# A change to a kernel

A Trainium2 kernel in Tile for eight cores. Each change is traced through the code before it is run; then its result is given, and at the end why.

## The inputs

From the reference program:

~~~python
D_MODEL = 1024
BATCH = 1
SEQ = 1024
DEPTH = 1
CHUNK = 64
N_MEM = 256
MIX_WIDTH = D_MODEL
N_GROUPS = 4
GROUP_WIDTH = MIX_WIDTH // N_GROUPS
HEAD_DIM = 64
N_HEADS_A = GROUP_WIDTH // HEAD_DIM
N_HEADS_C = GROUP_WIDTH // HEAD_DIM
N_HEADS_D = GROUP_WIDTH // HEAD_DIM
CONV_WIDTH_A = 4
POOL_WINDOWS = (2, 4, 8, 16)
POOL_GROUP = GROUP_WIDTH // len(POOL_WINDOWS)
LORA_DECAY = 64
LORA_ICLR = 64
Q_BLOCK = 128
N_MEM_HEADS = 4
MEM_HEAD_DIM = D_MODEL // N_MEM_HEADS
NORM_EPS = 1e-6
GN_EPS = 64e-5
MLSTM_F_BIAS = (3.0, 6.0)
FOX_F_BIAS = (1.0, 4.0)
IN_OFFSETS = {name: sum(s for _, s in IN_LAYOUT[:i]) for i, (name, _) in enumerate(IN_LAYOUT)}
IN_SPLITS = tuple(IN_OFFSETS[name] for name, _ in IN_LAYOUT[1:])
N_IN = sum(s for _, s in IN_LAYOUT)
MU_WIDTH = 3 * GROUP_WIDTH + LORA_DECAY + LORA_ICLR
MU_SPLITS = (GROUP_WIDTH, 2 * GROUP_WIDTH, 3 * GROUP_WIDTH, 3 * GROUP_WIDTH + LORA_DECAY)
kernel_name = "hybrid_parallel_group_streaming_encoder"
~~~

The reference program's inputs, by name, type and shape, before any split over the cores:

~~~text
x: bfloat16 [1, 1024, 1024]
mem: bfloat16 [1, 256, 1024]
pre_norm_g: bfloat16 [1, 1024]
post_norm_g: bfloat16 [1, 1024]
w_in: bfloat16 [1, 1024, 3724]
b_in: bfloat16 [1, 3724]
conv_a: bfloat16 [1, 4, 512]
norm_a_g: bfloat16 [1, 256]
pool_w: bfloat16 [1, 4, 64, 64]
pool_scale: bfloat16 [1, 256]
shift_mu_c: bfloat16 [1, 896]
decay_w0: bfloat16 [1, 256]
decay_w2: bfloat16 [1, 64, 256]
iclr_a0: bfloat16 [1, 256]
iclr_a2: bfloat16 [1, 64, 256]
key_k: bfloat16 [1, 256]
key_a: bfloat16 [1, 256]
bonus_u: bfloat16 [1, 256]
gn_c_g: bfloat16 [1, 256]
gn_c_b: bfloat16 [1, 256]
qk_norm_d: bfloat16 [1, 2, 64]
w_out: bfloat16 [1, 1024, 1024]
mem_norm_g: bfloat16 [1024]
xattn_pre_g: bfloat16 [1, 1024]
xattn_post_g: bfloat16 [1, 1024]
xattn_wq: bfloat16 [1, 1024, 1024]
xattn_wkv: bfloat16 [1, 1024, 2048]
xattn_wo: bfloat16 [1, 1024, 1024]
~~~

## The kernel

This version passes the check below. Parts that the changes do not touch are left out, as marked.

~~~python
import math
from contextlib import ExitStack
import ml_dtypes
import numpy as np
import concourse.bass as bass
from concourse import mybir
AF = mybir.ActivationFunctionType
OP = mybir.AluOpType
AX = mybir.AxisListType
f32 = mybir.dt.float32
bf = mybir.dt.bfloat16
NEG = -1e30
CL = -80.0
REF = 38.8
HEADS = ("core_a", "core_b")
ALL = [list(range(8))]
A_Q, A_K, A_V, A_I, A_F, A_Z = 0, 256, 512, 768, 772, 776
B_X, B_Z = 1032, 1288
C_R, C_K, C_V, C_W, C_A, C_Z = 1544, 1800, 2056, 2312, 2376, 2440
D_Q, D_K, D_V, D_F, D_Z = 2696, 2952, 3208, 3464, 3468
def input_shard_spec():
    h1 = (None, HEADS)
    return {
        "norm_a_g": h1, "pool_scale": h1, "decay_w0": h1, "iclr_a0": h1, "key_k": h1, "key_a": h1,
        "bonus_u": h1, "gn_c_g": h1, "gn_c_b": h1,
        "pool_w": (None, HEADS, None, None),
        "decay_w2": (None, None, HEADS), "iclr_a2": (None, None, HEADS),
        "xattn_wq": (None, None, HEADS), "xattn_wo": (None, HEADS, None),
        "mem": (None, "hbm", None),
    }
def _const_table():
    i = np.arange(128)
    r, c = i[:, None], i[None, :]
    blk = (r // 16) == (c // 16)
    cols = {}
    cols["ident"] = (r == c).astype(np.float32)
    cols["sublk"] = ((r < c) & blk).astype(np.float32)
    cols["ui"] = (r <= c).astype(np.float32)
    cols["su"] = (r < c).astype(np.float32)
    cols["ui2"] = cols["ui"]
    cols["md"] = ((r > c) & blk).astype(np.float32)
    cols["mo"] = ((r > c) & ~blk).astype(np.float32)
    cols["mbst"] = np.where(r > c, NEG, 0.0)
    cols["mbts"] = np.where(c > r, NEG, 0.0)
    cols["bones"] = ((r // 64) == (c // 64)).astype(np.float32)
    off, parts, o = {}, [], 0
    for k, v in cols.items():
        off[k] = (o, v.shape[1])
        o += v.shape[1]
        parts.append(v)
    return np.concatenate(parts, 1).astype(ml_dtypes.bfloat16), off
def _core_table():
    out = np.zeros((8, 128, 4 * 128 + 4), np.float32)
    t = np.arange(128)
    for pid in range(8):
        g, par = pid // 2, pid % 2
        win = (2, 4, 8, 16)[g]
        d = t[None, :] - t[:, None]
        main = ((d >= 0) & (d < win)) / float(win) - (d == 0)
        cnt = np.minimum(t + 1, win)[None, :]
        first = ((d >= 0) & (d < win)) / cnt - (d == 0)
        dp = d + 128
        prev = ((dp >= 0) & (dp < win)) / float(win)
        out[pid, :, 0:128] = main if par else first
        out[pid, :, 128:256] = main
        out[pid, :, 256:384] = prev * par
        out[pid, :, 384:512] = prev
        out[pid, :, 512] = par
        out[pid, :, 513] = NEG * (1 - par)
    return out.astype(ml_dtypes.bfloat16)
def kernel(tc, ins, outs):
    nc = tc.nc
    es = ExitStack()
    with es:
        es.enter_context(nc.allow_low_precision(reason="bf16 activations"))
        _body(tc, nc, ins, outs, es)
def _body(tc, nc, ins, outs, es):
    V, S, G, T = nc.vector, nc.scalar, nc.gpsimd, nc.tensor
    sp = es.enter_context(tc.sbuf_pool(name="sb", bufs=1))
    pp = es.enter_context(tc.psum_pool(name="ps", bufs=1))
    share = {
        "ev": ("x", 1), "x_my": ("xr", 1), "xr": ("xr", 1), "xh": ("WKa", 1), "WKa": ("WKa", 1), "h1": ("j2", 1), "rb": ("cqt", 1), "Wout": ("x", 1), "hT": ("hT", 1), "P2": ("hT", 1), "oall": ("hT", 1),
        "W3": ("W3", 1), "row": ("W3", 1), "crow": ("wqT", 1), "tail": ("W3", 1), "wqT": ("wqT", 1), "x1": ("wqT", 1), "Wt": ("Wt", 1), "gg": ("Wt", 1),
        "Wc": ("Wc", 1), "MS": ("Wc", 1), "Wa": ("Wa", 1), "zth": ("Wa", 1), "Wd": ("Wd", 1), "yT": ("Wd", 1),
        "dtmp": ("dtmp", 1), "yt": ("dtmp", 1), "U": ("U", 1), "zz": ("U", 1), "cat": ("dkl", 1), "dkl": ("dkl", 1), "cqt": ("cqt", 1), "dql": ("cqt", 1),
    }
    for n in ("X1", "D2", "D2T", "X2", "D4", "D4T", "R0", "X3", "D8", "X4", "E_", "ET", "R1", "E2", "E2T", "R2", "E4T", "R3"):
        share[n] = ("lv", 9)
    for n in ("cau", "cqu", "dku", "dks", "dkr", "dqu", "dqs", "dqr"):
        share[n] = ("t1", 4)
    for n in ("sqa", "sqc", "bng", "twt"):
        share[n] = ("t2", 2)
    def sb(name, shape, dt=bf):
        if name in share:
            return sp.tile(list(shape), dt, name=name, tag=share[name][0], bufs=share[name][1])
        return sp.tile(list(shape), dt, name=name)
    nbufs = {"c": 3, "ad": 2, "m": 2}
    cnt = [0]
    def ps(tag, dt=f32, cols=None):
        cnt[0] += 1
        return pp.tile([128, cols or (512 if dt == f32 else 1024)], dt, name=f"ps{cnt[0]}", tag=tag, bufs=nbufs[tag])
    def act(out, in_, func, **kw):
        return S.activation(out=out, in_=in_, func=func, **kw)
    def sigmoid(out, u, t):
        act(t, u, AF.Exp, scale=-1.0)
        act(t, t, AF.Ln, bias=cst[0:t.shape[0], 4:5])
        act(out, t, AF.Exp, scale=-1.0)
    S.preload_act_table_set("natural_log_exp_and_others")
    pid = nc.partition_id()
    hd = pid // 2
    par = pid % 2
    ctab_np, coff = _const_table()
    ctab_d = nc.inline_tensor(ctab_np, name="ctab")
    ptab_d = nc.inline_tensor(_core_table(), name="ptab")
    rowsA = sb("rowsA", [24, 128])
    S.dma_start(out=rowsA[0:8, :], in_=ins["pre_norm_g"][0].rearrange("(k p) -> k p", p=128))
    S.dma_start(out=rowsA[8:16, :], in_=ins["mem_norm_g"].rearrange("(k p) -> k p", p=128))
    S.dma_start(out=rowsA[16:24, :], in_=ins["xattn_pre_g"][0].rearrange("(k p) -> k p", p=128))
    xin = ins["x"]
    ct = sb("ct", list(ctab_np.shape))
    ctd = nc.sync.dma_start(out=ct[:], in_=ctab_d[:, :])
    RB, RMU, RS, RQK, RG = 0, 3724, 4620, 4940, 5068
    row = sb("row", [1, 5324])
    crow = sb("crow", [1, 2048])
    S.dma_start(out=row[:, RB:RMU], in_=ins["b_in"][:, :])
    S.dma_start(out=row[:, RMU:RS], in_=ins["shift_mu_c"][:, :])
    for i, n in enumerate(("decay_w0", "iclr_a0", "key_k", "key_a", "bonus_u")):
        G.dma_start(out=row[:, RS + 64 * i:RS + 64 * i + 64], in_=ins[n][:, :])
        if i == 0:
            G.dma_start(out=crow[:], in_=ins["conv_a"][0].rearrange("(o t) c -> o (t c)", o=1))
            G.dma_start(out=row[:, RQK:RG], in_=ins["qk_norm_d"][0].rearrange("(o g) c -> o (g c)", o=1))
    for i, n in enumerate(("norm_a_g", "pool_scale", "gn_c_g", "gn_c_b")):
        G.dma_start(out=row[:, RG + 64 * i:RG + 64 * i + 64], in_=ins[n][:, :])
    poolw = sb("poolw", [64, 64])
    G.dma_start(out=poolw[:], in_=ins["pool_w"][0, 0])
    xh = sb("xh", [128, 4 * 1024 + 8 * 514])
    xall = xh[:, 0:4096].rearrange("p (b d) -> p b d", b=4)
    hR = xh[:, 4096:4096 + 8 * 514].rearrange("p (k t) -> p k t", k=8)
    x8 = sb("x8", [8, 128])
    for b in range(4, 8):
        xd = nc.sync.dma_start(out=xall[:, b - 4, :], in_=xin[0, bass.ds(par * 512 + (b - 4) * 128, 128), :])
        if b == 5:
            nc.sync.dma_start(out=x8[:], in_=xin[0, bass.ds((1 - par) * 512 + 511, 1), :].rearrange("o (k p) -> (o k) p", p=128))
    after_x = []
    def C(name):
        o, n = coff[name]
        return ct[:, o:o + n]
    win = ins["w_in"][0].rearrange("(k p) c -> p k c", p=128)
    Wc = sb("Wc", [128, 8, 5, 64])
    def wload(dst, base):
        nc.sync.dma_start(out=dst, in_=win[:, :, bass.ds(hd * 64 + base, 64)])
    wload(Wc[:, :, 1, :], C_K)
    pt = sb("pt", [128, 516])
    nc.sync.dma_start(out=pt[:], in_=ptab_d[bass.ds(pid, 1)].rearrange("o p c -> (o p) c"))
    wad = nc.sync.dma_start(out=Wc[:, :, 3:5, :], in_=win[:, :, C_W:C_W + 128].rearrange("p k (g c) -> p k g c", c=64))
    after_x.append(wad)
    for d in after_x:
        tc.add_manual_dep(d.ins, xd.ins.name, mybir.DependencyInfo(mybir.DependencyClass.NoSync, mybir.DependencyReason.DATA), reason="x first")
    w2bd = sb("w2bd", [128, 2, 128])
    V.memset(w2bd[:], 0.0)
    w2d = [nc.sync.dma_start(out=w2bd[0:64, j, 0:64], in_=ins[n][0]) for j, n in enumerate(("decay_w2", "iclr_a2"))]
    for d in w2d:
        tc.add_manual_dep(d.ins, wad.ins.name, mybir.DependencyInfo(mybir.DependencyClass.NoSync, mybir.DependencyReason.DATA), reason="x first")
    wload(Wc[:, :, 0, :], C_R)
    wload(Wc[:, :, 2, :], C_V)
    NT = 460
    Wt = sb("Wt", [128, 8, NT])
    wload(Wt[:, :, 12:76], A_V)
    wload(Wt[:, :, 76:140], D_V)
    tcols = [(A_V, 12), (D_V, 76), (B_X, 140), (A_Z, 204), (D_Z, 268), (B_Z, 332), (C_Z, 396)]
    ident = C("ident")
    identf = sb("identf", [128, 128], f32)
    V.tensor_copy(out=identf[:], in_=ident)
    prm_ps = ps("m", bf)
    T.transpose(prm_ps[:, 0:24], rowsA[:], ident[0:24, 0:24])
    prm = sb("prm", [128, 56], f32)
    V.tensor_copy(out=prm[:, 32:56], in_=prm_ps[:, 0:24])
    wz = sb("wz", [128, 128])
    V.memset(wz[:], 0.0)
    wps = pp.tile([128, 512], f32, name="wps", tag="w", bufs=1)
    def warm(n):
        for _ in range(n):
            T.matmul(wps[:], lhsT=wz[:], rhs=wz[:].unsqueeze(1).to_broadcast([128, 4, 128]), start=True, stop=True)
    warm(8)
    onesr = sb("onesr", [1, 128])
    V.memset(onesr[:], 1.0)
    Bt = sb("Bt", [128, NT])
    gb = sb("gb", [128, 4, 64])
    reset = sb("reset", [128, 256])
    V.memset(reset[:], 1.0)
    V.memset(reset[:, 0:1], 0.0)
    V.memset(reset[:, 128:129], 0.0)
    bmk = sb("bmk", [8, 4, 128])
    V.tensor_copy(out=bmk[:], in_=ident[0:8, 4:8].unsqueeze(2).to_broadcast([8, 4, 128]))
    def pc(i):
        return prm[:, i:i + 1]
    cst = sb("cst", [128, 8], f32)
    for i, v in enumerate((REF, -REF, 1e-6, 15 * math.log(2.0), 1.0)):
        V.memset(cst[:, i:i + 1], v)
    sqj = sb("sqj", [128, 1024])
    ones8 = sb("ones8", [8, 8], f32)
    V.memset(ones8[:], 1.0)
    ss = sb("ss", [128, 10], f32)
    rstd = sb("rstd", [128, 9], f32)
    hT = sb("hT", [128, 8, 1024])
    def ld(out, in_):
        nc.sync.dma_start(out=out, in_=in_)
    def wl(dst, base):
        ld(dst, win[:, :, bass.ds(hd * 64 + base, 64)])
    Wd = sb("Wd", [128, 8, 2, 64])
    Wa = sb("Wa", [128, 8, 2, 64])
# ... lines 212 to 239 left out
    def xraw(b, tag):
        q = ps(tag, bf)
        for k in range(8):
            T.transpose(q[:, k * 128:(k + 1) * 128], xall[:, b - 4, k * 128:(k + 1) * 128], ident)
        act(sqj[:], xall[:, b - 4, :], AF.Square, accum_out=ss[:, b:b + 1])
        V.tensor_tensor(out=hR[:, :, 1 + (b - 4) * 128:1 + (b - 3) * 128], in0=q[:].rearrange("p (k t) -> p k t", k=8), in1=prmb[:].unsqueeze(2).to_broadcast([128, 8, 128]), op=OP.mult)
# ... lines 246 to 248 left out
    prs = ps("m")
    def prow(i, src):
        T.matmul(prs[0:64, i:i + 1], lhsT=src, rhs=onesr[:, 0:1], start=True, stop=True)
    def dyn(base):
        return row[:, bass.ds(hd * 64 + base, 64)]
# ... lines 254 to 320 left out
    ev2 = ev[:].rearrange("p r k t -> p r (k t)")
    with tc.collective(replica_groups=ALL, shared_outs=[ev2], sems=1) as cc:
        (recv,) = cc.sems
        inc = cc.remote_dma_broadcast_einops(ev2, h1[:].rearrange("p k t -> p (k t)"), remote_sem=recv, repeat="R p f -> S p R f")
        cc.wait_inc(recv, inc, acquire=[ev2])
    evh = ev[:].rearrange("p (j s) k t -> p s j k t", s=2)
    def half(h, k0, k1, t0, t1):
        return evh[:, bass.ds(h, 1), :, k0:k1, t0:t1]
# ... lines 329 to 332 left out
    xr = sb("xr", [128, 1024])
    for hf in range(2):
        ld(out=xr[hf * 64:hf * 64 + 64, :], in_=xin[0, bass.ds(pid * 64 + 512 * hf, 64), :])
    Wout = sb("Wout", [128, 2, 4, 1024])
    for p in range(2):
        for hf in range(2):
            g = ((0, 3), (1, 2))[p][hf]
            ld(out=Wout[hf * 64:hf * 64 + 64, p], in_=ins["w_out"][0, g * 256:(g + 1) * 256, :].rearrange("(h c) n -> c h n", c=64))
    pg = sb("pg", [128, 2, 1024])
    for i, n in enumerate(("post_norm_g", "xattn_post_g")):
        ld(out=pg[:, i, :], in_=ins[n][0:1, :].to_broadcast([128, 1024]))
    U = sb("U", [128, 5, 257])
    Sh = sb("Sh", [128, 5, 256])
    dtmp = sb("dtmp", [128, 5, 256])
    for gi, g in enumerate((1, 3, 4, 0, 2)):
        cg = ps("c")
        for k in range(8):
            for hf in range(2):
                T.matmul(cg[hf * 64:hf * 64 + 64, 0:257], lhsT=Wc[:, k, g, :], rhs=hR[:, k, 256 * hf:256 * hf + 257], start=(k == 0), stop=False)
        for hf in range(2):
            T.matmul(cg[hf * 64:hf * 64 + 64, 0:257], lhsT=brow[:, g * 64:g * 64 + 64], rhs=rmrow[:, 256 * hf:256 * hf + 257], start=False, stop=True)
        V.tensor_tensor(out=U[:, g, :], in0=cg[:, 0:257], in1=rb[:], op=OP.mult)
        V.tensor_scalar(out=dtmp[:, 2 * gi % 5], in0=U[:, g, 0:256], scalar1=pc(17 + g), scalar2=None, op0=OP.mult)
# ... lines 356 to 405 left out
    PC = sb("PC", [64, 2, 2], f32)
# ... lines 407 to 415 left out
    def r3(ap):
        return ap.rearrange("p (j t) -> p j t", j=2)
    KR = sb("KR", [128, 2, 2, 128])
# ... lines 419 to 426 left out
    MS = sb("MS", [128, 4, 512])
    Dm = sb("Dm", [128, 4, 128])
    Om = sb("Om", [128, 4, 128])
    m4 = ct[:, coff["sublk"][0]:coff["sublk"][0] + 512]
    for hf in range(2):
        lo = hf * 64
        ab = ps("c")
        for j in range(2):
            c = 2 * hf + j
            q = ps("c")
            T.matmul(q[:, 0:256], lhsT=bh[lo:lo + 64, j, :], rhs=KR[lo:lo + 64, j].rearrange("p a t -> p (a t)"), start=True, stop=True)
            T.matmul(q[:, 256:512], lhsT=kh[lo:lo + 64, j, :], rhs=KR[lo:lo + 64, j].rearrange("p a t -> p (a t)"), start=True, stop=True)
            T.matmul(ab[:, j * 128:(j + 1) * 128], lhsT=KR[lo:lo + 64, j, 0, :], rhs=bh[lo:lo + 64, j, :], start=True, stop=True)
            V.tensor_tensor(out=MS[:, c, :], in0=q[:], in1=m4, op=OP.mult)
        for dst, mk in ((Dm, "md"), (Om, "mo")):
            V.tensor_tensor(out=dst[:, 2 * hf:2 * hf + 2, :], in0=ab[:, 0:256].rearrange("p (j t) -> p j t", j=2), in1=C(mk).unsqueeze(1).to_broadcast([128, 2, 128]), op=OP.mult)
    DT = [MS[:, c, 0:128] for c in range(4)]
    ArbT = [MS[:, c, 128:256] for c in range(4)]
    AakT = [MS[:, c, 256:384] for c in range(4)]
    ArkT = [MS[:, c, 384:512] for c in range(4)]
    TK = sb("TK", [128, 2, 4, 2, 64])
# ... lines 448 to 454 left out
    def tok(c, qi):
        return TK[:, c % 2, qi, c // 2, :]
    def lvl(name, f, mode, extra=None, eng=None, w=128):
# ... lines 458 to 463 left out
        if mode == "copy":
            if eng == "v":
                V.tensor_copy(out=of, in_=qf)
            else:
                act(of, qf, AF.Copy)
        elif mode == "add":
# ... lines 470 to 492 left out
    E_ = lvl("E_", lambda c: (X4[:, c], Om[:, c]), "copy")
    ET = lvl("ET", lambda c: (Om[:, c], X4[:, c]), "copy", eng="v")
# ... lines 495 to 500 left out
    WZ = lvl("WZ", lambda c: (E4T[:, c], R3[:, c]), "negadd", R3)
# ... lines 502 to 507 left out
    MT = sb("MT", [64, 4, 64])
    NP = sb("NP", [64, 4, 64], f32)
# ... lines 510 to 514 left out
    def scan(st, c0, nsteps):
        for c in range(c0, nsteps):
            q = ps("c")
            T.matmul(q[0:64, 0:64], lhsT=MT[:, c], rhs=st[:, c], start=True, stop=True)
            V.scalar_tensor_tensor(out=st[:, c + 1], in0=q[0:64, 0:64], scalar=PCf[:, c:c + 1], in1=NP[:, c], op0=OP.mult, op1=OP.add)
# ... lines 520 to 523 left out
    sall = sb("sall", [64, 8, 64])
    with tc.collective(replica_groups=ALL, shared_outs=[sall[:]], sems=1) as cc:
        (recv,) = cc.sems
        inc = cc.remote_dma_broadcast_einops(sall[:], smid[:], remote_sem=recv, repeat="R p f -> S p R f")
        cc.wait_inc(recv, inc, acquire=[sall[:]])
    Qt = sb("Qt", [64, 4, 128])
    qq = ps("c")
    for c in range(4):
        T.matmul(qq[0:64, c * 128:(c + 1) * 128], lhsT=WZ[:, c, 0:64], rhs=ArbT[c], start=True, stop=True)
    for hf in range(2):
        V.tensor_tensor(out=Qt[:, 2 * hf:2 * hf + 2, :], in0=qq[0:64, hf * 256:(hf + 1) * 256].rearrange("p (j t) -> p j t", j=2), in1=KR[hf * 64:hf * 64 + 64, :, 1, :], op=OP.add)
    yi = ps("c")
    for c in range(4):
# ... lines 537 to 555 left out
    for b in (4, 5, 6, 7, 3, 0, 1, 2):
        n = 204 if b >= 3 else 140
        q = ps("m")
        for k in range(8):
# ... lines 560 to 573 left out
    V.tensor_scalar(out=bones64[:], in0=C("bones"), scalar1=1.0 / 64, scalar2=None, op0=OP.mult)
    def qknorm(nm, W, g, n, bias, gcol, dst):
        q = ps("ad")
        for k in range(8):
            for hf in range(2):
                st = hf * 512 if n == 512 else 512 + hf * 256
                T.matmul(q[hf * 64:hf * 64 + 64, 0:n], lhsT=W[:, k, g, :], rhs=hT[:, k, st:st + n], start=(k == 0), stop=(k == 7))
        u = sb(nm + "u", [128, n])
        act(u[:], q[:, 0:n], AF.Identity, bias=bias)
# ... lines 583 to 589 left out
        act(r[:], l[:], AF.Exp, scale=-0.5)
        for hf in range(2):
            sl = slice(hf * 64, hf * 64 + 64)
            V.scalar_tensor_tensor(out=dst[0:64, hf * n:(hf + 1) * n], in0=u[sl, :], scalar=gcol[sl, :], in1=r[sl, :], op0=OP.mult, op1=OP.mult)
    cdg = sb("cdg", [128, 8, 128])
    for i in range(8):
        G.tensor_scalar(out=cdg[:, i], in0=ident, scalar1=pc(9 + i), scalar2=None, op0=OP.mult)
    qa = sb("qa", [128, 512])
    ka = sb("ka", [128, 512])
    def conv(nm, g, n, dst):
        q = ps("ad")
        hal = 3 if n == 256 else 0
        for k in range(8):
            for hf in range(2):
                st = hf * 512 if n == 512 else 512 + hf * 256 - 3
                T.matmul(q[hf * 64:hf * 64 + 64, 0:n + hal], lhsT=Wa[:, k, g, :], rhs=hT[:, k, st:st + n + hal], start=(k == 0), stop=(k == 7))
        u = sb(nm + "u", [128, n + 4])
        if n == 512:
            act(u[:, 3:515], q[:], AF.Identity, bias=pc(g))
            V.memset(u[0:64, 0:3], 0.0)
            V.tensor_scalar(out=u[64:128, 0:3], in0=u[0:64, 512:515], scalar1=parc[0:64, 0:1], scalar2=None, op0=OP.mult)
        else:
            act(u[:, 0:259], q[:, 0:259], AF.Identity, bias=pc(g))
            V.tensor_scalar(out=u[0:64, 0:3], in0=u[0:64, 0:3], scalar1=parc[0:64, 0:1], scalar2=None, op0=OP.mult)
# ... lines 614 to 619 left out
        if n == 512:
            V.scalar_tensor_tensor(out=dst[:], in0=th[:], scalar=1.0, in1=p2[:, 0:n], op0=OP.mult, op1=OP.mult)
            return
        for hf in range(2):
            sl = slice(hf * 64, hf * 64 + 64)
            for d0 in (0, 64):
                V.scalar_tensor_tensor(out=dst[d0:d0 + 64, hf * n:(hf + 1) * n], in0=th[sl, :], scalar=1.0, in1=p2[sl, 0:n], op0=OP.mult, op1=OP.mult)
    conv("ca", 1, 512, ka)
    conv("cq", 0, 256, qa)
# ... lines 629 to 638 left out
    for i in range(2):
        zs = zth[:, 2 * i:2 * i + 2]
        zf = sp.tile([128, 2, 256], f32, name=f"zf{i}", tag="j2", bufs=1)
# ... lines 642 to 714 left out
    st2 = sb("st2", [64, 5, 64])
    V.tensor_scalar(out=st2[:, 0], in0=sall[:, bass.ds((pid // 2) * 2, 1), :].rearrange("p o f -> p (o f)"), scalar1=parc[0:64, 0:1], scalar2=None, op0=OP.mult)
    scan(st2, 0, 3)
    yp = ps("c")
    for c in range(4):
        T.matmul(yp[:, c * 64:c * 64 + 64], lhsT=Qt[:, c], rhs=st2[:, c], start=True, stop=True)
    Y = sb("Y", [128, 4, 64], f32)
# ... lines 722 to 741 left out
    for t in range(4):
        for half in range(2):
            q = ps("ad")
            n = 512 if half == 0 else 128 * (t + 1)
            lh = qaug[:, t * 128:(t + 1) * 128]
            if half == 0:
                T.matmul(q[:], lhsT=lh, rhs=kaug[:, 0:512], start=True, stop=True)
            else:
                T.matmul(q[:, 0:n], lhsT=lh, rhs=kaug[:, 512:512 + n], start=True, stop=False)
                T.matmul(q[:, n - 128:n], lhsT=ident, rhs=C("mbts"), start=False, stop=True)
# ... lines 752 to 757 left out
    act(qaug[64:65, :], mr[64:65, :], AF.Copy)
    P2 = sb("P2", [128, 2, 8, 512])
    Pa, Pd = P2[:, 0], P2[:, 1]
    for b in range(8):
        o = 0 if b < 4 else (b - 4) * 128
        q = ps("ad")
        T.matmul(q[:, o:512], lhsT=kaug[:, b * 128:(b + 1) * 128], rhs=qaug[:, o:512], start=True, stop=b < 4)
        if b >= 4:
            T.matmul(q[:, o:o + 128], lhsT=ident, rhs=C("mbst"), start=False, stop=True)
        act(Pd[:, b, o:512], q[:, o:512], AF.Exp)
    for b0 in range(4):
        qs = [ps("ad"), ps("ad")]
        for i in range(2):
            b = b0 + 4 * i
            o = 0 if b < 4 else b0 * 128
            T.matmul(qs[i][:, o:512], lhsT=ka[i * 64:i * 64 + 64, b0 * 128:(b0 + 1) * 128], rhs=qa[i * 64:i * 64 + 64, o:512], start=True, stop=True)
        for i in range(2):
            b = b0 + 4 * i
            o = 0 if b < 4 else b0 * 128
            wx = sp.tile([128, 512], bf, name=f"wx{b}", tag="wx", bufs=2)
            if b < 4:
                act(wx[:], ng, AF.Exp, bias=cs[:, 0, b:b + 1])
            else:
                act(wx[:, o:o + 128], ngm[:, b - 4], AF.Exp, bias=cs[:, 0, b:b + 1])
                if b < 7:
                    act(wx[:, o + 128:512], ng[:, o + 128:512], AF.Exp, bias=cs[:, 0, b:b + 1])
            V.scalar_tensor_tensor(out=Pa[:, b, o:512], in0=qs[i][:, o:512], scalar=0.125, in1=wx[:, o:512], op0=OP.mult, op1=OP.mult)
    nums = []
    for g, Pm in enumerate((Pa, Pd)):
        q = ps("ad")
        for t in range(4):
            for b in range(5 + t):
                T.matmul(q[:, t * 65:t * 65 + 65], lhsT=Pm[:, b, t * 128:(t + 1) * 128], rhs=vx[:, b, g, :], start=(b == 0), stop=(b == 4 + t))
        n_ = sb(f"num{g}", [128, 4, 65], f32)
        V.tensor_copy(out=n_[:], in_=q[:, 0:260].rearrange("p (t c) -> p t c", t=4))
        nums.append(n_)
    na, nd = nums
    ad_ = sb("ad_", [128, 4], f32)
    V.scalar_tensor_tensor(out=ad_[:], in0=na[:, :, 64], scalar=-1.0, in1=na[:, :, 64], op0=OP.mult, op1=OP.max)
    V.tensor_tensor(out=ad_[:], in0=ad_[:], in1=em[:], op=OP.max)
    V.scalar_tensor_tensor(out=ad_[:], in0=ad_[:], scalar=1e-6, in1=ad_[:], op0=OP.mult, op1=OP.mult)
    sqa = sb("sqa", [128, 4, 64], f32)
    V.tensor_tensor(out=sqa[:], in0=na[:, :, 0:64], in1=na[:, :, 0:64], op=OP.mult)
    msa = sb("msa", [128, 4], f32)
    V.reduce_sum(out=msa[:], in_=sqa[:], axis=AX.X)
    V.scalar_tensor_tensor(out=msa[:], in0=msa[:], scalar=1.0 / 64, in1=ad_[:], op0=OP.mult, op1=OP.add)
    rsa = sb("rsa", [128, 4], f32)
    act(rsa[:], msa[:], AF.Ln)
    act(rsa[:], rsa[:], AF.Exp, scale=-0.5)
    ya = sb("ya", [128, 4, 64])
    V.tensor_tensor(out=ya[:], in0=na[:, :, 0:64], in1=rsa[:].unsqueeze(2).to_broadcast([128, 4, 64]), op=OP.mult)
    V.tensor_tensor(out=ya[:], in0=ya[:], in1=gb[:, 0, :].unsqueeze(1).to_broadcast([128, 4, 64]), op=OP.mult)
    V.tensor_tensor(out=yt[:, :, 0, :], in0=ya[:], in1=zz[:, :, 0, :], op=OP.mult)
    rcd = sb("rcd", [128, 4], f32)
    V.reciprocal(out=rcd[:], in_=nd[:, :, 64])
    yd = sb("yd", [128, 4, 64])
    V.tensor_tensor(out=yd[:], in0=nd[:, :, 0:64], in1=rcd[:].unsqueeze(2).to_broadcast([128, 4, 64]), op=OP.mult)
    V.tensor_tensor(out=yt[:, :, 1, :], in0=yd[:], in1=zz[:, :, 1, :], op=OP.mult)
    bp = ps("m")
    for t in range(4):
        i = 0 if t == 0 else 1
        T.matmul(bp[0:64, t * 128:(t + 1) * 128], lhsT=ux[:, t + 1, :], rhs=pt[:, i * 128:(i + 1) * 128], start=True, stop=False)
        T.matmul(bp[0:64, t * 128:(t + 1) * 128], lhsT=ux[:, t, :], rhs=pt[:, (2 + i) * 128:(3 + i) * 128], start=False, stop=True)
    pl = sb("pl", [64, 512])
    act(pl[:], bp[0:64, :], AF.Copy)
    bm_ = ps("m")
    for t in range(4):
        T.matmul(bm_[:, t * 64:t * 64 + 64], lhsT=pl[:, t * 128:(t + 1) * 128], rhs=poolw[:], start=True, stop=True)
    yb = sb("yb", [128, 4, 64])
    V.tensor_tensor(out=yb[:], in0=bm_[:, 0:256].rearrange("p (t c) -> p t c", t=4), in1=gb[:, 1, :].unsqueeze(1).to_broadcast([128, 4, 64]), op=OP.mult)
    V.tensor_tensor(out=yt[:, :, 2, :], in0=yb[:], in1=zz[:, :, 2, :], op=OP.mult)
    mss = sb("mss", [128, 1], f32)
    m1 = act(sqj[:], mem_sb[:], AF.Square, accum_out=mss[:])
    tc.add_manual_dep(m1.ins, mile.ins.name, mybir.DependencyInfo(mybir.DependencyClass.NoSync, mybir.DependencyReason.DATA), reason="later")
    V.tensor_scalar(out=mss[:], in0=mss[:], scalar1=1.0 / 1024, scalar2=1e-6, op0=OP.mult, op1=OP.add)
    mrs = sb("mrs", [128, 1], f32)
    act(mss[:], mss[:], AF.Ln)
    act(mrs[:], mss[:], AF.Exp, scale=-0.5)
    mdg = sb("mdg", [128, 128])
    V.tensor_scalar(out=mdg[:], in0=ident, scalar1=mrs[:, 0:1], scalar2=None, op0=OP.mult)
    mT = sb("mT", [128, 8, 128])
    for i in range(2):
        q = ps("m")
        for j in range(4):
            k = 4 * i + j
            T.matmul(q[:, j * 128:(j + 1) * 128], lhsT=mem_sb[:, k * 128:(k + 1) * 128], rhs=mdg[:], start=True, stop=True)
        V.tensor_tensor(out=mT[:, 4 * i:4 * i + 4, :], in0=q[:].rearrange("p (k t) -> p k t", k=4), in1=prm[:, 40 + 4 * i:44 + 4 * i].unsqueeze(2).to_broadcast([128, 4, 128]), op=OP.mult)
    KVT = sb("KVT", [128, 4, 128])
    q = ps("m")
    for i, W in enumerate((Wk, Wk, Wv, Wv)):
        d0 = (i % 2) * 128
        for k in range(8):
            T.matmul(q[:, i * 128:(i + 1) * 128], lhsT=W[:, k, d0:d0 + 128], rhs=mT[:, k], start=(k == 0), stop=(k == 7))
    act(KVT[:].rearrange("p a t -> p (a t)"), q[:], AF.Copy)
    wqT = sb("wqT", [128, 2, 1024])
    for d in range(2):
        q = ps("m", bf)
        for k in range(8):
            T.transpose(q[:, k * 128:(k + 1) * 128], Wq[:, k, d * 128:(d + 1) * 128], ident)
        act(wqT[:, d], q[:], AF.Copy)
    WK = sb("WK", [128, 8, 128])
    for i in range(2):
        q = ps("m")
        for j in range(4):
            k = 4 * i + j
            for d in range(2):
                T.matmul(q[:, j * 128:(j + 1) * 128], lhsT=wqT[:, d, k * 128:(k + 1) * 128], rhs=KVT[:, d], start=(d == 0), stop=(d == 1))
        V.tensor_tensor(out=WK[:, 4 * i:4 * i + 4, :], in0=q[:].rearrange("p (k t) -> p k t", k=4), in1=prm[:, 48 + 4 * i:52 + 4 * i].unsqueeze(2).to_broadcast([128, 4, 128]), op=OP.mult)
    VW = sb("VW", [128, 1024])
    for i in range(2):
        q = ps("m")
        for d in range(2):
            T.matmul(q[:], lhsT=KVT[:, 2 + d], rhs=Wo[:, d, i * 512:(i + 1) * 512], start=(d == 0), stop=(d == 1))
        act(VW[:, i * 512:(i + 1) * 512], q[:], AF.Copy)
    WKa = sb("WKa", [128, 8, 8, 128])
    VWa = sb("VWa", [128, 8, 1024])
    for dst, src in ((WKa[:].rearrange("p r k m -> p r (k m)"), WK[:].rearrange("p k m -> p (k m)")), (VWa[:], VW[:])):
        with tc.collective(replica_groups=ALL, shared_outs=[dst], sems=1) as cc:
            (recv,) = cc.sems
            inc = cc.remote_dma_broadcast_einops(dst, src, remote_sem=recv, repeat="R p f -> S p R f")
            cc.wait_inc(recv, inc, acquire=[dst])
    yT = sb("yT", [128, 2, 8, 64])
    ytp = ps("c", bf)
    for p in range(2):
        for t in range(4):
            o = p * 512 + t * 128
            T.transpose(ytp[:, o:o + 128], yt[:, t, 2 * p:2 * p + 2, :].rearrange("p g c -> p (g c)"), ident)
        f = (V.tensor_copy, lambda out, in_: act(out, in_, AF.Copy))[p]
        f(out=yT[:, p].rearrange("q s t -> q (s t)"), in_=ytp[:, p * 512:(p + 1) * 512])
    yr = sb("yr", [128, 2, 8, 64])
    with tc.collective(replica_groups=ALL, shared_outs=[yr[:]], sems=1) as cc:
        (recv,) = cc.sems
        inc = cc.remote_dma_broadcast_einops(yr[:], yT[:], remote_sem=recv, rearrange="R q p S t -> S q p R t")
        cc.wait_inc(recv, inc, acquire=[yr[:]])
    yo = [ps("ad"), ps("ad")]
    for i in range(8):
        p, h = i // 4, i % 4
        for n in range(2):
            T.matmul(yo[n][:], lhsT=yr[:, p, 2 * h:2 * h + 2, :].rearrange("q r t -> q (r t)"), rhs=Wout[:, p, h, n * 512:(n + 1) * 512], start=(i == 0), stop=(i == 7))
    def rms_parts(srcs, nm):
        s2 = sb(nm + "s", [128, 2], f32)
        for n in range(2):
            act(sqj[:, n * 512:(n + 1) * 512], srcs[n], AF.Square, accum_out=s2[:, n:n + 1])
        s1 = sb(nm + "t", [128, 1], f32)
        V.tensor_tensor(out=s1[:], in0=s2[:, 0:1], in1=s2[:, 1:2], op=OP.add)
        act(s1[:], s1[:], AF.Ln, scale=1.0 / 1024, bias=cst[:, 2:3])
        r = sb(nm + "r", [128, 1], f32)
        act(r[:], s1[:], AF.Exp, scale=-0.5)
        return r
    r1 = rms_parts([yo[0][:], yo[1][:]], "n1")
    x1 = sb("x1", [128, 1024], f32)
    tail = sb("tail", [128, 6, 1024])
    x1b, tm, ob = tail[:, 0], tail[:, 1], tail[:, 2]
    x1p = tail[:, 3].rearrange("p (k t) -> p k t", k=8)
    pe = tail[:, 4].rearrange("p (h m) -> p h m", h=4)
    pT = tail[:, 5].rearrange("p (k t) -> p k t", k=8)
    for n in range(2):
        sl = slice(n * 512, (n + 1) * 512)
        V.scalar_tensor_tensor(out=tm[:, sl], in0=yo[n][:], scalar=r1[:, 0:1], in1=pg[:, 0, sl], op0=OP.mult, op1=OP.mult)
        V.tensor_tensor(out=x1[:, sl], in0=tm[:, sl], in1=xr[:, sl], op=OP.add)
        act(x1b[:, sl], x1[:, sl], AF.Copy)
        q = ps("m", bf)
        for j in range(4):
            T.transpose(q[:, j * 128:(j + 1) * 128], x1b[:, (4 * n + j) * 128:(4 * n + j + 1) * 128], ident)
        V.tensor_copy(out=x1p[:, 4 * n:4 * n + 4, :].rearrange("p k t -> p (k t)"), in_=q[:, 0:512])
    r2 = rms_parts([x1[:, 0:512], x1[:, 512:1024]], "n2")
    sc = sb("sc", [128, 1], f32)
    V.tensor_scalar(out=sc[:], in0=r2[:], scalar1=1.0 / 16, scalar2=None, op0=OP.mult)
    lg = [ps("ad"), ps("ad")]
    for n in range(2):
        for k in range(8):
            T.matmul(lg[n][:], lhsT=x1p[:, k], rhs=WKa[:, 4 * n:4 * n + 4, k, :], start=(k == 0), stop=(k == 7))
    lmx = sb("lmx", [128, 4], f32)
    nb = sb("nb", [128, 4], f32)
    sm = sb("sm", [128, 4], f32)
    for n in range(2):
        V.reduce_max(out=lmx[:, 2 * n:2 * n + 2], in_=lg[n][:].rearrange("p (h m) -> p h m", h=2), axis=AX.X)
        V.tensor_scalar(out=nb[:, 2 * n:2 * n + 2], in0=lmx[:, 2 * n:2 * n + 2], scalar1=sc[:, 0:1], scalar2=-1.0, op0=OP.mult, op1=OP.mult)
        for h in range(2):
            i = 2 * n + h
            act(pe[:, i, :], lg[n][:, h * 256:(h + 1) * 256], AF.Exp, scale=sc[:, 0:1], bias=nb[:, i:i + 1], accum_out=sm[:, i:i + 1])
    rs = sb("rs", [128, 4], f32)
    for n in range(2):
        V.reciprocal(out=rs[:, 2 * n:2 * n + 2], in_=sm[:, 2 * n:2 * n + 2])
        V.tensor_tensor(out=pe[:, 2 * n:2 * n + 2, :], in0=pe[:, 2 * n:2 * n + 2, :], in1=rs[:, 2 * n:2 * n + 2].unsqueeze(2).to_broadcast([128, 2, 256]), op=OP.mult)
        q = ps("m", bf)
        for j in range(4):
            i = 4 * n + j
            T.transpose(q[:, j * 128:(j + 1) * 128], pe[:, i // 2, (i % 2) * 128:(i % 2) * 128 + 128], ident)
        act(pT[:, 4 * n:4 * n + 4, :].rearrange("p k t -> p (k t)"), q[:, 0:512], AF.Copy)
    oo = [ps("ad"), ps("ad")]
    for n in range(2):
        for k in range(8):
            T.matmul(oo[n][:], lhsT=pT[:, k], rhs=VWa[:, k, n * 512:(n + 1) * 512], start=(k == 0), stop=(k == 7))
    r3_ = rms_parts([oo[0][:], oo[1][:]], "n3")
    oall = sb("oall", [128, 8, 1024])
    for n in range(2):
        sl = slice(n * 512, (n + 1) * 512)
        V.scalar_tensor_tensor(out=tm[:, sl], in0=oo[n][:], scalar=r3_[:, 0:1], in1=pg[:, 1, sl], op0=OP.mult, op1=OP.mult)
        V.tensor_tensor(out=ob[:, sl], in0=tm[:, sl], in1=x1[:, sl], op=OP.add)
    with tc.collective(replica_groups=ALL, shared_outs=[oall[:]], sems=1) as cc:
        (recv,) = cc.sems
        inc = cc.remote_dma_broadcast_einops(oall[:], ob, remote_sem=recv, repeat="R p f -> S p R f")
        cc.wait_inc(recv, inc, acquire=[oall[:]])
    for hf in range(2):
        nc.sync.dma_start(out=outs[0][0, hf * 512:(hf + 1) * 512, :].rearrange("(r t) d -> t r d", t=64), in_=oall[hf * 64:hf * 64 + 64])
~~~

## The check

Each version is built for the chip and then run in the instruction-level simulator with its race detector on. The run must end, and the outputs must be finite and agree with the reference within bounds. A version can fail by a data race, a semaphore race, a deadlock, NaN or inf, wrong values, a read of memory that it has not written, or a refusal by the build. The simulator fills memory that was never written with NaN and refuses most reads of bytes that still belong to an earlier tile. Tile gives a tile its slot at its first write; tiles of one tag take their slots in the order in which the code first writes them, while other ready work may be reordered; a deadlock over slots is found when the kernel is built. The race detector takes semaphore waits and drains, with what follows from them, as order. Queue order serves between TensorE's matmuls and transposes, except in the row-tile case below; on another engine it does not order a compute instruction's write after an earlier compute instruction's read, whatever the distance. It also counts as data races, when nothing orders them, two engines on one PSUM bank and 32-partition quadrant, reads included; two matmuls from different row tiles of one tiling mode into one bank and quadrant; and two Pool instructions in which different Q7 cores both read or both write the same 16 partitions, the cores being counted from each operand's start partition. A wait on an engine's compute instruction covers its earlier compute instructions. Most reads of SBUF or PSUM bytes last written under another tensor's name are refused, padding included.

## Change 1, to the kernel above

~~~diff
--- before.py
+++ after.py
@@ -4,6 +4,8 @@
 import numpy as np
 import concourse.bass as bass
 from concourse import mybir
+from concourse.libnrt import PhysicalAddress, get_dma_mask_from_physical, logical_to_physical_core_id
+from concourse.kernels.custom_comms.operand import DstId, remote_transfer
 AF = mybir.ActivationFunctionType
 OP = mybir.AluOpType
 AX = mybir.AxisListType
@@ -955,9 +957,22 @@
         sl = slice(n * 512, (n + 1) * 512)
         V.scalar_tensor_tensor(out=tm[:, sl], in0=oo[n][:], scalar=r3_[:, 0:1], in1=pg[:, 1, sl], op0=OP.mult, op1=OP.mult)
         V.tensor_tensor(out=ob[:, sl], in0=tm[:, sl], in1=x1[:, sl], op=OP.add)
-    with tc.collective(replica_groups=ALL, shared_outs=[oall[:]], sems=1) as cc:
+    with tc.collective(replica_groups=ALL, shared_outs=[oall[:]], sems=1, alternate_barrier_sems=True) as cc:
         (recv,) = cc.sems
-        inc = cc.remote_dma_broadcast_einops(oall[:], ob, remote_sem=recv, repeat="R p f -> S p R f")
-        cc.wait_inc(recv, inc, acquire=[oall[:]])
-    for hf in range(2):
-        nc.sync.dma_start(out=outs[0][0, hf * 512:(hf + 1) * 512, :].rearrange("(r t) d -> t r d", t=64), in_=oall[hf * 64:hf * 64 + 64])
+        for arm in tc.SwitchCoreId([mybir.EngineType.Pool], n=128):
+            me = arm.logical % 8
+            ps_, pd_ = (logical_to_physical_core_id(g, 0, trn_type="TRN2") for g in (arm.logical, arm.logical - me))
+            if me == 0:
+                mask = 0
+                for r in range(1, 8):
+                    m = get_dma_mask_from_physical(logical_to_physical_core_id(arm.logical + r, 0, trn_type="TRN2"), ps_)
+                    mask += bin(m).count("1")
+                cc.wait_entry_barrier(synchronizes=[oall[:]])
+                cc.wait_inc(recv, mask, acquire=[oall[:]])
+            else:
+                pa = PhysicalAddress.from_phys(pd_)
+                cc.remote_dma_fused([remote_transfer(dst_ids=[DstId(rid=pa.rid, pnc=pa.pnc)], dma_engine_mask=get_dma_mask_from_physical(ps_, pd_), remote_sem=recv.sem, src=ob, dst=oall[:, me, :])])
+    with tc.If(pid == 0):
+        for hf in range(2):
+            nc.sync.dma_start(out=outs[0][0, hf * 512:hf * 512 + 64, :], in_=ob[hf * 64:hf * 64 + 64, :])
+            nc.sync.dma_start(out=outs[0][0, hf * 512 + 64:(hf + 1) * 512, :].rearrange("(r t) d -> t r d", t=64), in_=oall[hf * 64:hf * 64 + 64, 1:8, :])
~~~

### Trace

1. The diff, hunk by hunk.
 - Imports: `PhysicalAddress`, `get_dma_mask_from_physical`, `logical_to_physical_core_id`, `DstId`, `remote_transfer`. No memory is touched.
 - Last collective: gains `alternate_barrier_sems=True`; `shared_outs` is still `oall[:]`, [128, 8, 1024] bf16, tag `hT`, one slot; one semaphore `recv`.
 - The broadcast of `ob` becomes a `SwitchCoreId` on Pool. Arm 0 waits on the entry barrier and on `recv`; arms 1 to 7 send `ob` to core 0 at `oall[:, me, :]`.
 - The output stores move under `tc.If(pid == 0)`. Rows of rank 0 come from `ob`, the rest from `oall[:, 1:8]`.
 - No PSUM bank and no new tile is involved; the local names `ps_` and `pd_` do not shadow `ps`.

2. Arm indices. `me = arm.logical % 8` gives 0..7. For logical 0: `me` 0, `ps_` and `pd_` both physical core of 0. For logical 3: `me` 3, `ps_` that of 3, `pd_` that of 0. For logical 7: `me` 7, and again `pd_` that of 0. With `n=128`, logical 11 gives `me` 3 and destination 8, the base of its own group. Does each sender hit its own slice? `dst=oall[:, me, :]` has 128 partitions by 1024 bf16, the shape of `ob = tail[:, 2]`. Seven disjoint slices, 1 to 7, land on core 0. The shapes and addresses agree, provided that the tile sits at the same address on every core, which one program text for eight cores gives.

3. Semaphore count on core 0. Arm 0 sums, for r = 1..7, `bin(m).count("1")` where `m` comes from `(core r, core 0)`. A sender calls `get_dma_mask_from_physical(ps_, pd_)`, which for core 3 is `(core 3, core 0)`. The argument order is therefore source, destination in both places, and the terms match sender by sender. If a mask has w engines, the sum is w1+...+w7. The Trainium skill's DMA page says each participating engine's last descriptor is an ordered +1 write which lands only after that engine's data. That fits one count per mask bit, so the wait could be met only when all seven transfers have landed in full. How `remote_dma_fused` picks its per-engine increment is not printed; if it padded each transfer to 16, a narrower mask's total would pass early. The code passes the mask itself as `dma_engine_mask`, and nothing printed supports the padding.

4. Can different increments meet the wait? The waited value is the full total, and only seven senders raise `recv` on core 0, one transfer each. No partial value is read as meaning one particular sender. On cores 1 to 7 `recv` is neither raised nor waited on, because every transfer names core 0. No stale count arises there. With one wait at the sum, the in-flight sharing that the DMA page warns of does not mislead: the total needs every increment.

5. Write after earlier reads on core 0. `oall` takes the slot of `hT` and then `P2`. `Pa` and `Pd` are read by the `nums` matmuls. Could a fast core write into `P2` while core 0 still reads it? `cc.wait_entry_barrier(synchronizes=[oall[:]])` in arm 0 names the region. The sending arms have no explicit call. The removed path had none either, so a send method of the collective has to take it by itself; this is builder behaviour. There is also an independent line of order: each core's `ob` depends on `lg`, thus on `WKa`, and on `yr`. The `yr` collective's wait needs core 0's `yT`, which needs `yt`, which needs `na` and `nd`, copies made after the `nums` matmuls that read `P2`. So through data alone every sender is behind core 0's last read of `P2`. This closes whatever the barrier does.

6. Is `oall` written before it is read? The stores read `oall[hf * 64:hf * 64 + 64, 1:8, :]`; slices 1..7 are exactly the ones sent. Slice 0 is never written on core 0, and the new code never reads it. `acquire=[oall[:]]` in arm 0 ties the sync-queue store to the Pool wait. On other cores the stores are skipped by the `If`, and their unwritten `oall` is not read.

7. Source `ob`. Two `V.tensor_tensor` calls, n = 0 and 1, write columns 0..511 and 512..1023 before the collective. Both the remote send and the local store read it, and Tile tracks both. Nothing overwrites `tail[:, 2]` afterwards, so no write can follow these reads. The end of a sender's kernel overwrites nothing either.

8. Output rows. For hf = 0, the local store fills rows 0..63 from `ob[0:64]`; the second fills 64..511, 448 rows as 7 by 64, with row 64+64(r-1)+t from partition t, slice r. For hf = 1, rows 512..575 come from `ob[64:128]`, and 576..1023 from partitions 64..127. The old pattern put row hf*512+64r+t at partition hf*64+t, slice r; the two agree at r = 0, 3 and 7. Core r holds `xin` rows `pid * 64 + 512 * hf`, which is the same order. All four stores touch disjoint DRAM rows, on sync, without a cast.

9. `tc.If(pid == 0)`. Does the comparison form a runtime condition? The documented form is `tc.If(rv < n)`; `pid` is a runtime value since `pid // 2` feeds `bass.ds`. The printed lines do not show whether an equality could fall back to a Python bool. The stores inside run as a unit on core 0 after the acquire. All earlier instructions stand outside the block, and no tile is first written within it.

10. Deadlock. Core 0 waits on seven senders; the senders wait on at most the entry barrier, which core 0 enters before its `recv` wait, in the order of the two lines. `wait_entry_barrier` stands before `wait_inc`, so a circular wait is not formed. `alternate_barrier_sems` keeps this barrier off the semaphores of the preceding one; no later collective follows.

11. Cores 1 to 7 no longer write `outs[0]`. Is this a failure? Previously each core stored the full 1024 rows, so the output was replicated. If every core's copy is compared, seven copies stay unwritten and would be non-finite. No printed line says which copy is compared; `input_shard_spec` covers only inputs. This stays an open risk, not a shown fault.

12. Weighing. The addresses, counts, slot order and row maps close on printed lines. The remaining risks are the reading of replicated outputs, then the builder's handling of the new calls. The riskiest new access is the remote write into the old `P2` slot, closed by the chain through `yT`, `yr` and `ob`, and its read, closed by `cc.wait_inc(recv, mask, acquire=[oall[:]])`. The forecast is a pass, with NaN on the other cores' outputs as the main alternative.

Verdict before the run: it passes the check (chance of passing: 64 in 100).

### Result

The version passed the check.

## Why change 1 passed

A near version read memory that it had not written, or went out of bounds:

~~~text
concourse.bass_interp.WorkerFailure: Worker process crashed during simulation: 2 (exit code 1), 3 (exit code 1), 4 (exit code 1), 5 (exit code 1), 6 (exit code 1), 7 (exit code 1), 8 (exit code 1)
Worker 2 raised RuntimeError: Attempt to read data for sbuf tensor oall_1677 (id: 209) accessed memory that's potentially conflicting with
- hT_190 (line 97, id: 29)
- P2_1245 (line 97, id: 161)
~~~

From that version to this one:

~~~diff
--- before.py
+++ after.py
@@ -973,5 +973,6 @@
                 pa = PhysicalAddress.from_phys(pd_)
                 cc.remote_dma_fused([remote_transfer(dst_ids=[DstId(rid=pa.rid, pnc=pa.pnc)], dma_engine_mask=get_dma_mask_from_physical(ps_, pd_), remote_sem=recv.sem, src=ob, dst=oall[:, me, :])])
-    for hf in range(2):
-        nc.sync.dma_start(out=outs[0][0, hf * 512:hf * 512 + 64, :], in_=ob[hf * 64:hf * 64 + 64, :])
-        nc.sync.dma_start(out=outs[0][0, hf * 512 + 64:(hf + 1) * 512, :].rearrange("(r t) d -> t r d", t=64), in_=oall[hf * 64:hf * 64 + 64, 1:8, :])
+    with tc.If(pid == 0):
+        for hf in range(2):
+            nc.sync.dma_start(out=outs[0][0, hf * 512:hf * 512 + 64, :], in_=ob[hf * 64:hf * 64 + 64, :])
+            nc.sync.dma_start(out=outs[0][0, hf * 512 + 64:(hf + 1) * 512, :].rearrange("(r t) d -> t r d", t=64), in_=oall[hf * 64:hf * 64 + 64, 1:8, :])
~~~

The riskiest place is the read of `oall`, because the push now goes to one core only. Only `me == 0` receives slices 1 to 7; the arms for `me` 1 to 7 send `ob` and get nothing. `oall` has the tag `hT`, shared with `hT` and `P2`, so on those seven cores its slot still holds bytes written under the earlier names.

The near version stored from `oall[hf * 64:hf * 64 + 64, 1:8, :]` on every core. Seven workers, 2 to 8, crashed, likely cores 1 to 7. Worker 2's message says that a read of `oall_1677` conflicts with `hT_190` and `P2_1245`. The line that prevents this is `with tc.If(pid == 0):`, the only difference between the two versions. The deciding rule, which the check states, is that most reads of bytes last written under another tensor's name are refused.

On core 0 the store reads only 1:8, and row block 0 comes from `ob`. `cc.wait_inc` executes nothing by itself; the store after the join waits for the largest count announced by any arm, which is core 0's total. The old `P2` reads come before any sender's `ob`, through `nums`, `yt`, `yT`, `yr` and `x1`.

On a chip. No chip run of this version is shown, and a pass in the simulator leaves that open.

The trace in hindsight. The deciding step is 6: "On other cores the stores are skipped by the `If`".

Step 6 is false in "ties the sync-queue store to the Pool wait": without `block_collective=True` there is no Pool wait, and the store itself waits. Step 4 is false in "On cores 1 to 7 `recv` is neither raised nor waited on": the join pads the other arms up to the largest count. Step 10 is false in "in the order of the two lines": `wait_inc` executes nothing in arm 0, and core 0's `recv` wait comes only at the store after the join, so it is not the order of these two lines that keeps a circular wait from forming.

Guesses: step 3's per-engine count, step 5's entry by the sending arms, step 9's condition, and step 10's reading of `alternate_barrier_sems`. The pass settles that `tc.If(pid == 0)` builds and that, in this check, step 11's unstored copies on cores 1 to 7 cause no failure. It does not establish the internal reason for step 10's claim.

To carry over. When a broadcast becomes a push to one core, check that every read of the receive buffer, after the join too, is limited to the core and the slices that receive, above all where its tag reuses an earlier tile's slot.
